# A change to a kernel

A Trainium2 kernel in Tile for eight cores. Each change is traced through the code before it is run; then its result is given, and at the end why.

## The inputs

From the reference program:

~~~python
D_MODEL = 2048
BATCH = 1
SEQ = 256
DEPTH = 1
EPS = 1e-6
BLOCK_Q = 128
CONV_WIDTH = D_MODEL // 2
CONV_GROUPS = 8
CONV_TAPS = 3
FOX_HEAD_DIM = 128
FOX_HEADS = (D_MODEL // 2) // FOX_HEAD_DIM
FOX_WIDTH = FOX_HEADS * FOX_HEAD_DIM
MEM_TOKENS = 256
MEM_HEADS = 4
MEM_HEAD_DIM = (D_MODEL // 2) // MEM_HEADS
MEM_WIDTH = MEM_HEADS * MEM_HEAD_DIM
N_BRANCHES = 3
D_FF = 4 * D_MODEL
IN_COLS = 3 * CONV_WIDTH + 3 * FOX_WIDTH + FOX_HEADS + MEM_WIDTH + N_BRANCHES * D_MODEL
kernel_name = "hybrid_gated_conv_fox_memxattn_block"
_drawn_inputs = setup_float32
def setup_float32(seed: int = 0) -> dict:
    key = jax.random.key(0)
    ks = jax.random.split(key, 20)
    f32 = jnp.float32
    def nrm(k, shape, fan_in):
        return jax.random.normal(k, shape, f32) * (fan_in ** -0.5)
    def gain(k, n):
        return 1.0 + 0.02 * jax.random.normal(k, (n,), f32)
    return {
        "x": jax.random.normal(ks[0], (BATCH, SEQ, D_MODEL), f32),
        "mem": jax.random.normal(ks[1], (BATCH, MEM_TOKENS, D_MODEL), f32),
        "norm1_g": gain(ks[2], D_MODEL),
        "w_in": nrm(ks[3], (D_MODEL, IN_COLS), D_MODEL),
        "b_f": jax.random.uniform(ks[4], (FOX_HEADS,), f32, minval=1.0, maxval=4.0),
        "conv_w": nrm(ks[5], (CONV_TAPS, CONV_WIDTH), CONV_TAPS),
        "fox_q_g": gain(ks[6], FOX_HEAD_DIM),
        "fox_k_g": gain(ks[7], FOX_HEAD_DIM),
        "mem_norm_g": gain(ks[8], D_MODEL),
        "w_mem_kv": nrm(ks[9], (D_MODEL, 2 * MEM_WIDTH), D_MODEL),
        "mem_q_g": gain(ks[10], MEM_HEAD_DIM),
        "mem_k_g": gain(ks[11], MEM_HEAD_DIM),
        "w_conv_out": nrm(ks[12], (CONV_WIDTH, D_MODEL), CONV_WIDTH),
        "w_fox_out": nrm(ks[13], (FOX_WIDTH, D_MODEL), FOX_WIDTH),
        "w_mem_out": nrm(ks[14], (MEM_WIDTH, D_MODEL), MEM_WIDTH),
        "w_out": nrm(ks[15], (D_MODEL, D_MODEL), D_MODEL),
        "norm2_g": gain(ks[16], D_MODEL),
        "w_up": nrm(ks[17], (D_MODEL, D_FF), D_MODEL),
        "w_down": nrm(ks[18], (D_FF, D_MODEL), D_FF),
    }
def setup_float32(seed=0):
    import zlib
    import numpy as np
    out = dict(_drawn_inputs(seed))
    spreads = {}
    factors = {'norm1_g': 2.925,
     'fox_q_g': 27.696,
     'fox_k_g': 32.698,
     'mem_norm_g': 8.0,
     'mem_q_g': 8.0,
     'mem_k_g': 8.0,
     'norm2_g': 13.016}
    for name, (base, spread) in spreads.items():
        noise = np.random.default_rng([zlib.crc32(name.encode()), seed]).standard_normal(out[name].shape)
        drawn = base * np.exp(spread * noise) if base else spread * noise
        out[name] = __import__('jax').numpy.asarray(drawn.astype(out[name].dtype))
    for name, factor in factors.items():
        out[name] = (out[name] * factor).astype(out[name].dtype)
    return out
def setup_inputs():
    return {k: jnp.asarray(v).astype(jnp.bfloat16) for k, v in setup_float32(0).items()}
~~~

## The kernel

This version passes the check below. Parts that the changes do not touch are left out, as marked.

~~~python
# ... lines 1 to 6 stand in the diff
ALU = mybir.AluOpType
AX = mybir.AxisListType
ENG = mybir.EngineType
G8 = [list(range(8))]
EPS = 1e-6
def input_shard_spec():
    return {
        "w_up": (None, C),
        "w_down": (C, None),
        "w_conv_out": (None, C),
        "w_fox_out": (None, C),
        "w_mem_out": (None, C),
        "w_out": (None, C),
        "conv_w": (None, C),
        "b_f": (C,),
    }
def kernel(tc, ins, outs):
    nc = tc.nc
    out = outs[0][0]
    with (
        tc.sbuf_pool(name="const", bufs=1) as cp,
        tc.sbuf_pool(name="w4", bufs=8) as w4,
        tc.sbuf_pool(name="w8", bufs=5) as w8,
        tc.sbuf_pool(name="wo", bufs=1) as wo,
        tc.sbuf_pool(name="act", bufs=1) as ap,
        tc.sbuf_pool(name="big", bufs=1) as bp,
        tc.sbuf_pool(name="tmp", bufs=2) as tp,
        tc.psum_pool(name="pmm", bufs=5) as pm,
        tc.psum_pool(name="ptr", bufs=3) as pt,
        tc.manual_schedule(engines={ENG.PE, ENG.SP, ENG.DVE, ENG.Activation}),
    ):
        def psum():
            return pm.tile([128, 512], F32, name="mm")
        def exchange(dst, src, stream, **pat):
            with tc.collective(replica_groups=G8, shared_outs=[dst], sems=1, stream=stream) as cc:
# ... lines 42 to 54 stand in the diff
            chain.append(d)
        xr = bp.tile([128, 6144], BF, name="xr", tag="raw")[:, 0:4096].rearrange("p (t c) -> p t c", t=2)
        for t in range(2):
            load(xr[:, t, :], x[t * 128:(t + 1) * 128, :])
        pid = nc.sync.partition_id()
        vpid = nc.vector.partition_id()
        rows = 0
        vrow = {}
        def vecload(tile, names):
            nonlocal rows
            r0 = rows
            for nm, n in names:
                src = ins[nm][:, :] if nm == "conv_w" else ins[nm][:].rearrange("(k p) -> k p", p=128)
                nc.sync.dma_start(out=tile[rows - r0:rows - r0 + n, :], in_=src)
                vrow[nm] = rows
# ... lines 70 to 102 stand in the diff
        for i in range(3):
            w = w8.tile([128, 16, 256], BF, name=f"wg{i}", tag="w8")
            for h in range(2):
                wslice(w[:, h * 8:(h + 1) * 8, :], W, pid * 256 + (7176 + i * 2048), 256, h * 8, h * 8 + 8)
            wg.append(w)
        wbo = []
        for nm in ("w_conv_out", "w_fox_out", "w_mem_out"):
            w = wo.tile([128, 8, 256], BF, name=nm + "_sb")
            load(w[:], ins[nm].rearrange("(k p) c -> p k c", p=128))
            wbo.append(w)
        wout = w8.tile([128, 16, 256], BF, name="wout", tag="w8")
        for h in range(2):
            load(wout[:, h * 8:(h + 1) * 8, :], ins["w_out"][h * 1024:(h + 1) * 1024].rearrange("(k p) c -> p k c", p=128))
        wup = []
        for i in range(4):
            w = w8.tile([128, 16, 256], BF, name=f"wup{i}", tag="w8")
            for h in range(2):
                load(w[:, h * 8:(h + 1) * 8, :], ins["w_up"][h * 1024:(h + 1) * 1024, i * 256:(i + 1) * 256].rearrange("(k p) c -> p k c", p=128))
            wup.append(w)
        wdn = []
        for i in range(8):
            w = w4.tile([128, 2048], BF, name=f"wdn{i}", tag="w4")
            load(w[:], ins["w_down"][i * 128:(i + 1) * 128, :])
            wdn.append(w)
        wz = cp.tile([128, 512], BF, name="wz")
        nc.vector.memset(wz[:], 0.0)
        dmy = cp.tile([128, 1], F32, name="dmy")
        nc.scalar.activation(dmy[:], wz[:, 0:1], ACT.Exp)
        ones_f = cp.tile([128, 256], F32, name="ones_f")
        nc.gpsimd.memset(ones_f[:], 1.0)
        idf = cp.tile([128, 128], F32, name="idf")
        nc.gpsimd.affine_select(out=idf[:], in_=ones_f[:, 0:128], pattern=[[1, 128]], compare_op=ALU.is_equal, fill=0.0, base=0, channel_multiplier=-1)
        mhalf = cp.tile([128, 4], F32, name="mhalf")
        nc.gpsimd.memset(mhalf[:], -0.5)
        oneb = cp.tile([128, 1], BF, name="oneb")
        nc.gpsimd.memset(oneb[:], 1.0)
        tri = cp.tile([128, 256], F32, name="tri")
        nc.gpsimd.affine_select(out=tri[:], in_=ones_f[:], pattern=[[1, 256]], compare_op=ALU.is_ge, fill=0.0, base=0, channel_multiplier=-1)
        cmask = cp.tile([128, 128], BF, name="cmask")
        nc.gpsimd.affine_select(out=cmask[:], in_=wz[:, 0:128], pattern=[[-1, 128]], compare_op=ALU.is_ge, fill=-1e30, base=0, channel_multiplier=1)
        idb = cp.tile([128, 128], BF, name="idb")
        nc.vector.tensor_copy(idb[:], idf[:])
        idh = cp.tile([128, 128], FP16, name="idh")
        nc.vector.tensor_copy(idh[:], idf[:])
        a2s = bp.tile([128, 8, 256], FP16, name="a2s", tag="e4a")
        nc.gpsimd.memset(a2s[:], 0.0)
        PT = tp.tile([128, 4, 128], BF, name="PT", bufs=1)
        nc.gpsimd.memset(PT[:, 2, :], 0.0)
        u = tp.tile([128, 258], F32, name="u", bufs=1)
        nc.gpsimd.memset(u[:, 0:2], 0.0)
        vc = cp.tile([128, 64], F32, name="vc")
        def warm(n):
            ps = psum()
            for j in range(n):
                nc.tensor.matmul(ps[:], wz[:, 0:128], wz[:], start=True, stop=True)
        def col(nm, i=0, n=1):
            j = vrow[nm] + i
# ... lines 160 to 238 stand in the diff
        nc.tensor.matmul(ps[:, 0:128], idb[:], cmask[:], start=False, stop=True)
        nc.tensor.matmul(ps[:, 128:256], spb[:, 0, :], tri[:, 0:128], start=True, stop=True)
        nc.tensor.matmul(ps[:, 256:384], spb[:, 0, :], tri[:, 128:256], start=True, stop=False)
        nc.tensor.matmul(ps[:, 256:384], spb[:, 1, :], tri[:, 0:128], start=False, stop=False)
# ... lines 243 to 253 stand in the diff
        def fill(n):
            while n > 0 and gstate[0] < len(gq_):
                b, i, sl = gq_[gstate[0]]
                w = sl.stop - sl.start
                if gstate[1] == 0:
                    gstate[2] = psum()
                k = gstate[1]
                nc.tensor.matmul(gstate[2][:, 0:w], wg[b][:, k, i * 128:(i + 1) * 128], hT[:, k, sl], start=k == 0, stop=k == 15)
                n -= 1
                gstate[1] += 1
                if gstate[1] == 16:
                    nc.scalar.activation(gt[:, i, b, sl], gstate[2][:, 0:w], ACT.Tanh, scale=0.5)
                    gstate[0] += 1
                    gstate[1] = 0
        yall = ap.tile([128, 3, 256], BF, name="y")
        sqf = tp.tile([128, 2, 256], BF, name="sqf", bufs=1)
        for i in (1, 0):
            nc.vector.tensor_tensor(sqf[:, i:i + 1, :], blk(3 + i), blk(3 + i), op=ALU.mult)
        gq = cp.tile([128, 1], F32, name="gq")
        nc.vector.tensor_scalar(gq[:], col("fox_q_g"), 1.0 / math.sqrt(128), None, ALU.mult)
        sps = psum()
        for j in range(4):
            nc.tensor.matmul(sps[:, j:j + 1], sqf[:, j // 2, (j % 2) * 128:(j % 2 + 1) * 128], oneb[:], start=True, stop=True)
        rfa = tp.tile([128, 4], F32, name="rfa", bufs=1)
        rf = cp.tile([128, 4], F32, name="r_fox")
        nc.vector.tensor_scalar(rfa[:], sps[:, 0:4], 1.0 / 128, EPS, ALU.mult, ALU.add)
        rpow(rf[:], rfa[:])
        qkT = ap.tile([128, 2, 256], FP16, name="qkT")
        nc.vector.tensor_scalar(qkT[:, 0:1, :], blk(3), gq[:], None, ALU.mult)
        vT = tp.tile([128, 256], FP16, name="vT", bufs=1)
        nc.vector.tensor_copy(vT[:].unsqueeze(1), blk(5))
        def bcast(r, js):
            rbs = []
            for j in js:
                rb = tp.tile([128, 128], F32, name="rb", bufs=2)
                nc.vector.tensor_scalar(rb[:], ones_f[:, 0:128], r[:, j:j + 1], None, ALU.mult)
                rbs.append(rb)
            kps = psum()
# ... lines 292 to 303 stand in the diff
        tps = pt.tile([128, 1024], FP16, name="tr")
        for t in range(2):
            nc.tensor.transpose(tps[:, t * 128:(t + 1) * 128], vT[:, t * 128:(t + 1) * 128], idh[:])
        nc.scalar.copy(vsb[:].rearrange("p a b -> p (a b)"), tps[:, 0:256])
        fill(6)
        def softmax(src, n, scale, P):
            mx = tp.tile([128, 1], F32, name="mx")
            nm = tp.tile([128, 1], F32, name="nm")
            sm = tp.tile([128, 1], F32, name="sm")
            rs = tp.tile([128, 1], F32, name="rsm")
            nc.vector.reduce_max(mx[:], src, axis=AX.X)
            if scale is None:
                nc.vector.tensor_scalar(nm[:], mx[:], -1.0, None, ALU.mult)
                nc.scalar.activation(P, src, ACT.Exp, bias=nm[:], accum_out=sm[:])
            else:
                nc.vector.tensor_scalar(nm[:], mx[:], scale, -1.0, ALU.mult, ALU.mult)
                nc.scalar.activation(P, src, ACT.Exp, bias=nm[:], scale=scale, accum_out=sm[:])
            def finish():
                nc.vector.reciprocal(rs[:], sm[:])
                nc.vector.tensor_scalar(P, P, rs[:], None, ALU.mult)
            return finish
        P0 = tp.tile([128, 128], BF, name="P0", bufs=1)
        P1 = tp.tile([128, 256], BF, name="P1", bufs=1)
        lps = psum()
        nc.tensor.matmul(lps[:, 128:384], qkT[:, 0, 128:256], qkT[:, 1, :], start=True, stop=True)
        nc.tensor.matmul(lps[:, 0:128], qkT[:, 0, 0:128], qkT[:, 1, 0:128], start=True, stop=True)
        L = ap.tile([128, 384], F32, name="L")
        nc.vector.scalar_tensor_tensor(L[:, 128:384], lps[:, 128:384], rf[:, 1:2], bias[:, 1:3, :].rearrange("p a b -> p (a b)"), ALU.mult, ALU.add)
        f1 = softmax(L[:, 128:384], 256, None, P1[:])
        nc.vector.scalar_tensor_tensor(L[:, 0:128], lps[:, 0:128], rf[:, 0:1], bias[:, 0, :], ALU.mult, ALU.add)
        f0 = softmax(L[:, 0:128], 128, None, P0[:])
        f1()
        f0()
        nc.vector.tensor_tensor(u[:, 2:258].unsqueeze(1), blk(1), blk(2), op=ALU.mult)
        cy = tp.tile([128, 256], F32, name="cy", bufs=1)
        nc.vector.tensor_scalar(cy[:], u[:, 2:258], col("conv_w", 2), None, ALU.mult)
        nc.vector.scalar_tensor_tensor(cy[:], u[:, 1:257], col("conv_w", 1), cy[:], ALU.mult, ALU.add)
        nc.vector.scalar_tensor_tensor(cy[:], u[:, 0:256], col("conv_w", 0), cy[:], ALU.mult, ALU.add)
        nc.vector.tensor_tensor(yall[:, 0, :].unsqueeze(1), blk(0), cy[:].unsqueeze(1), op=ALU.mult)
        fill(22)
        tps = pt.tile([128, 1024], BF, name="tr")
        nc.tensor.transpose(tps[:, 128:256], P1[:, 0:128], idb[:])
        nc.tensor.transpose(tps[:, 256:384], P1[:, 128:256], idb[:])
        nc.tensor.transpose(tps[:, 0:128], P0[:], idb[:])
        nc.vector.tensor_copy(PT[:, 0:2, :].rearrange("p a b -> p (a b)"), tps[:, 0:256])
        nc.vector.tensor_copy(PT[:, 3, :], tps[:, 256:384])
        fill(6)
        ps = psum()
        for m in range(2):
            nc.tensor.matmul(ps[:, 0:256], vsb[:, m, :], PT[:, 2 * m:2 * m + 2, :].rearrange("p a b -> p (a b)"), start=m == 0, stop=m == 1)
        nc.scalar.copy(yall[:, 1, :], ps[:, 0:256])
        evy = bp.tile([128, 6144], BF, name="evy", tag="raw")
# ... lines 356 to 408 stand in the diff
        for i in range(2):
            tps = pt.tile([128, 1024], BF, name="tr")
            for t in range(2):
                nc.tensor.transpose(tps[:, t * 128:(t + 1) * 128], xo[:, t, i * 128:(i + 1) * 128], idb[:])
            nc.scalar.copy(xoT[:, i, :], tps[:, 0:256])
        def fill_to(idx):
            n = 16 * (idx - gstate[0]) - gstate[1]
            fill(n)
# ... lines 417 to 424 stand in the diff
                ps = psum()
# ... lines 426 to 445 stand in the diff
            for i in range(2):
                ps = psum()
                for k in range(16):
                    nc.tensor.matmul(ps[:, 0:128], wout[:, k, i * 128:(i + 1) * 128], evg[t][:, k // 2, (k % 2) * 128:(k % 2 + 1) * 128], start=k == 0, stop=k == 15)
                nc.vector.scalar_tensor_tensor(x1[:, i, sl], ps[:, 0:128], 0.5, xoT[:, i, sl], ALU.mult, ALU.add)
                nc.vector.tensor_scalar(h2[t][:, i, :], x1[:, i, sl], g2o[:, i:i + 1], None, ALU.mult)
            exchange(evh[t], h2[t][:].rearrange("p i f -> p (i f)"), "cd"[t], **AG)
        fill_to(6)
        o_cf(0)
        o_mem(0)
        fill_to(8)
        o_cf(1)
        o_mem(1)
        w_out(0)
        warm(3)
        w_out(1)
        uT = bp.tile([128, 8, 256], BF, name="uT", tag="hT_x")
        og = ap.tile([128, 2, 256], BF, name="og")
        evo = bp.tile([128, 4096], BF, name="evo", tag="xn")
        nst = [0]
        def stream():
            nst[0] += 1
            return "bcdaef"[nst[0] % 6]
        def up(t, jj):
            sl = slice(t * 128, (t + 1) * 128)
            ps = psum()
            for j in (2 * jj, 2 * jj + 1):
                for k in range(16):
                    nc.tensor.matmul(ps[:, (j % 2) * 128:(j % 2 + 1) * 128], wup[jj][:, k, (j % 2) * 128:(j % 2 + 1) * 128], evh[t][:, k // 2, (k % 2) * 128:(k % 2 + 1) * 128], start=k == 0, stop=k == 15)
            rl = tp.tile([128, 2, 128], F32, name="rl")
            nc.scalar.activation(rl[:].rearrange("p a b -> p (a b)"), ps[:, 0:256], ACT.Relu)
            nc.vector.tensor_tensor(uT[:, 2 * jj:2 * jj + 2, sl], rl[:], rl[:], op=ALU.mult)
        up(0, 0)
        xsq = ap.tile([128, 2, 256], BF, name="xsq")
        nc.scalar.activation(xsq[:], x1[:], ACT.Square)
        sps = psum()
        for t in range(2):
            for i in range(2):
                nc.tensor.matmul(sps[:, t:t + 1], xsq[:, i, t * 128:(t + 1) * 128], oneb[:], start=i == 0, stop=i == 1)
        ssp = ap.tile([128, 2], F32, name="ssp")
        nc.vector.tensor_copy(ssp[:], sps[:, 0:2])
        x1t = ap.tile([128, 2, 256], F32, name="x1t")
        for t in range(2):
            tps = psum()
            for i in range(2):
                nc.tensor.transpose(tps[:, i * 128:(i + 1) * 128], x1[:, i, t * 128:(t + 1) * 128], idf[:])
            nc.scalar.copy(x1t[:, t, :], tps[:, 0:256])
        evs = ap.tile([128, 8, 2], F32, name="evs")
        exchange(evs[:], ssp[:], "a", **AG)
        up(0, 1)
        up(1, 0)
        up(1, 1)
        st = tp.tile([128, 2], F32, name="st", bufs=1)
        nc.vector.tensor_reduce(st[:], evs[:].rearrange("p r t -> p t r"), axis=AX.X, op=ALU.add)
        ms = cp.tile([128, 2], F32, name="ms")
        nc.vector.tensor_scalar(ms[:], st[:], 1.0 / 2048, EPS, ALU.mult, ALU.add)
        s2 = cp.tile([128, 2], F32, name="s2")
        nc.vector.reciprocal(s2[:], ms[:])
        for jj in (2, 3):
            for t in range(2):
                up(t, jj)
        def down(t, c0, cw, direct=False):
            sl = slice(t * 128, (t + 1) * 128)
            ps = psum()
            n = 8 * cw
            for j in range(8):
                nc.tensor.matmul(ps[:, 0:n], uT[:, j, sl], wdn[j][:].rearrange("p (s c) -> p s c", s=8)[:, :, c0:c0 + cw], start=j == 0, stop=j == 7)
            part = tp.tile([128, 512], BF, name="part", bufs=5)[:, 0:n].rearrange("p (s c) -> p s c", s=8)
            nc.scalar.copy(part.rearrange("p s c -> p (s c)"), ps[:, 0:n])
            pv = ps[:, 0:n].rearrange("p (s c) -> p s c", s=8)
            if direct:
                xs = tp.tile([128, cw], F32, name="xs", bufs=1)
                nc.vector.tensor_scalar(xs[:], x1t[:, t, c0:c0 + cw], ms[:, t:t + 1], None, ALU.mult)
                nc.vector.tensor_tensor(part[:, bass.ds(vpid, 1), :], pv[:, bass.ds(vpid, 1), :], xs[:].unsqueeze(1), op=ALU.add)
                evp = bp.tile([128, 8, n], BF, name="evd", tag="e4")
                exchange(evp[:], part.rearrange("p s c -> p (s c)"), stream(), **AG)
                def finish():
                    warm(5)
                    rps = psum()
                    for r in range(8):
                        nc.tensor.matmul(rps[:, 0:n], idb[:], evp[:, r, :], start=r == 0, stop=r == 7)
                    fin = tp.tile([128, 8, cw], BF, name="fin", bufs=1)
                    nc.vector.tensor_scalar(fin[:], rps[:, 0:n].rearrange("p (s c) -> p s c", s=8), s2[:, t:t + 1], None, ALU.mult)
                    nc.sync.dma_start(out=out[t * 128:(t + 1) * 128, :].rearrange("p (s c) -> p s c", s=8)[:, :, c0:c0 + cw], in_=fin[:])
                return finish
            evp = tp.tile([128, 512], BF, name="evp", bufs=5)[:, 0:n].rearrange("p (s c) -> p s c", s=8)
            exchange(evp, part, stream(), **A2A)
            def finish():
                sm = tp.tile([128, cw], F32, name=f"smr{cw}")
                nc.vector.tensor_reduce(sm[:], evp.rearrange("p r c -> p c r"), axis=AX.X, op=ALU.add)
                nc.vector.scalar_tensor_tensor(og[:, t, c0:c0 + cw], sm[:], s2[:, t:t + 1], x1t[:, t, c0:c0 + cw], ALU.mult, ALU.add)
            return finish
        def gather(t, c0, c1):
            dst = evo[:, t * 2048 + 8 * c0:t * 2048 + 8 * c1].rearrange("p (s c) -> p s c", s=8)
            exchange(dst, og[:, t, c0:c1], stream(), **AG)
            return lambda: nc.sync.dma_start(out=out[t * 128:(t + 1) * 128, :].rearrange("p (s c) -> p s c", s=8)[:, :, c0:c1], in_=dst)
# ... lines 542 to 560 left out
~~~

## The check

Each version is built for the chip and then run in the instruction-level simulator with its race detector on. The run must end, and the outputs must be finite and agree with the reference within bounds. A version can fail by a data race, a semaphore race, a deadlock, NaN or inf, wrong values, a read of memory that it has not written, or a refusal by the build. The simulator fills memory that was never written with NaN and refuses most reads of bytes that still belong to an earlier tile. Tile gives a tile its slot at its first write; tiles of one tag take their slots in the order in which the code first writes them, while other ready work may be reordered; a deadlock over slots is found when the kernel is built.

## Change 1, to the kernel above

~~~diff
--- before.py
+++ after.py
@@ -1,6 +1,7 @@
 import math
 import concourse.bass as bass
 from concourse import mybir
+from concourse.replica_groups import get_cc_xor_peer_info
 C = ("core_a", "core_b", "hbm")
 BF, FP16, F32 = mybir.dt.bfloat16, mybir.dt.float16, mybir.dt.float32
 ACT = mybir.ActivationFunctionType
@@ -42,13 +43,20 @@
                 (recv,) = cc.sems
                 inc = cc.remote_dma_broadcast_einops(dst, src, remote_sem=recv, **pat)
                 cc.wait_inc(recv, inc, acquire=[dst])
+        def pair_exchange(dst, src, stream):
+            with tc.collective(replica_groups=G8, shared_outs=[dst], sems=1, stream=stream) as cc:
+                (recv,) = cc.sems
+                for arm in tc.SwitchCoreId([ENG.Pool]):
+                    peer = get_cc_xor_peer_info(arm.logical, 1, node_id_4=arm.node_id_4)
+                    cc.remote_dma(dst, src, remote_sem=recv, pid=peer.peer_pid, routing_id=peer.peer_routing_id, dma_engine_mask=peer.peer_dma_mask)
+                cc.wait_inc(recv, 16, acquire=[dst])
         AG = dict(repeat="R p f -> S p R f")
         A2A = dict(rearrange="R p S f -> S p R f")
         x = ins["x"][0]
         mem = ins["mem"][0]
         W = ins["w_in"]
         chain = []
-        def load(out_, in_, depth=2):
+        def load(out_, in_, depth=3):
             d = nc.sync.dma_start(out=out_, in_=in_)
             if len(chain) >= depth:
                 tc.add_manual_dep(d.ins, chain[-depth].ins.name, mybir.DependencyInfo(mybir.DependencyClass.Sync, mybir.DependencyReason.DATA), reason="pace")
@@ -70,33 +78,32 @@
                 rows += n
         vecA = cp.tile([32, 128], BF, name="vecA")
         vecload(vecA, (("norm1_g", 16), ("mem_norm_g", 16)))
-        def wslice(tile, src, off, n, k0=0, k1=16, depth=2):
+        def wslice(tile, src, off, n, k0=0, k1=16, depth=3):
             load(tile, src[k0 * 128:k1 * 128, bass.ds(off, n)].rearrange("(k p) c -> p k c", p=128), depth)
         w6 = [w8.tile([128, 16, 256], BF, name=f"w6_{i}", tag="w8") for i in range(3)]
         def load6(i):
             for h in range(2):
                 wslice(w6[i][:, h * 8:(h + 1) * 8, :], W, pid * 768 + i * 256, 256, h * 8, h * 8 + 8)
         load6(0)
+        par = pid % 2
+        mr = bp.tile([128, 2, 1024], BF, name="mr", tag="e4")
+        load(mr[:], mem[:, bass.ds(par * 1024, 1024)].rearrange("(t p) c -> p t c", p=128))
         load6(1)
-        mr_t = bp.tile([128, 4096], BF, name="mr", tag="e4")
-        mr = mr_t[:].rearrange("p (t c) -> p t c", t=2)
-        for t in range(2):
-            load(mr[:, t, :], mem[t * 128:(t + 1) * 128, :])
         load6(2)
-        wf = wo.tile([128, 16, 8], BF, name="wf")
-        load(wf[:], W[:, 6144:6152].rearrange("(k p) c -> p k c", p=128))
+        def load4(src, off, name):
+            w = w4.tile([128, 8, 256], BF, name=name, tag="w4")
+            load(w[:], src[bass.ds(par * 1024, 1024), bass.ds(off, 256)].rearrange("(k p) c -> p k c", p=128))
+            return w
+        head = pid // 2
+        wmk = load4(ins["w_mem_kv"], head * 256, "wmk")
+        wf = wo.tile([128, 2, 8], BF, name="wf")
+        load(wf[:], W[bass.ds(pid * 256, 256), 6144:6152].rearrange("(k p) c -> p k c", p=128))
         vecB = cp.tile([32, 128], BF, name="vecB")
         bfc = cp.tile([128, 1], BF, name="bfc")
         vecload(vecB, (("norm2_g", 16), ("conv_w", 3), ("fox_q_g", 1), ("fox_k_g", 1), ("mem_q_g", 2), ("mem_k_g", 2)))
         nc.sync.dma_start(out=bfc[:], in_=ins["b_f"][:].partition_broadcast(128))
-        def load4(src, off, name):
-            w = w4.tile([128, 16, 128], BF, name=name, tag="w4")
-            for h in range(2):
-                wslice(w[:, h * 8:h * 8 + 8, :], src, off, 128, h * 8, h * 8 + 8)
-            return w
-        wmq = load4(W, pid * 128 + 6152, "wmq")
-        wmk = load4(ins["w_mem_kv"], pid * 128, "wmk")
-        wmv = load4(ins["w_mem_kv"], pid * 128 + 1024, "wmv")
+        wmv = load4(ins["w_mem_kv"], head * 256 + 1024, "wmv")
+        wmq = load4(W, head * 256 + 6152, "wmq")
         xo = ap.tile([128, 2, 256], BF, name="xo")
         load(xo[:], x[:, bass.ds(pid * 256, 256)].rearrange("(t p) c -> p t c", p=128))
         wg = []
@@ -160,79 +167,103 @@
             return vc[:, j:j + n]
         def rpow(dst, a):
             nc.gpsimd.tensor_tensor(dst, a, mhalf[:, 0:dst.shape[-1]], op=ALU.pow)
-        def norm(raw, nm):
-            xn = bp.tile([128, 2, 2048], FP16, name="xn", tag="xn")
-            ss = tp.tile([128, 4], F32, name="ss")
-            a = tp.tile([128, 2], F32, name="ssa")
-            r = cp.tile([128, 2], F32, name="r_" + nm)
-            for t in range(2):
-                nc.scalar.activation(xn[:, t, 0:1024].bitcast(BF), raw[:, t, 0:1024], ACT.Square, accum_out=ss[:, 2 * t:2 * t + 1])
-                nc.vector.scalar_tensor_tensor(xn[:, t, 1024:2048].bitcast(BF), raw[:, t, 1024:2048], 1.0, raw[:, t, 1024:2048], ALU.mult, ALU.mult, accum_out=ss[:, 2 * t + 1:2 * t + 2])
-                nc.vector.tensor_scalar(a[:, t:t + 1], ss[:, 2 * t:2 * t + 1], ss[:, 2 * t + 1:2 * t + 2], 2048 * EPS, ALU.add, ALU.add)
-                rpow(r[:, t:t + 1], a[:, t:t + 1])
-            for t in range(2):
-                for h in range(2):
-                    sl = slice(h * 1024, (h + 1) * 1024)
-                    nc.vector.tensor_scalar(xn[:, t, sl], raw[:, t, sl], r[:, t:t + 1], math.sqrt(2048), ALU.mult, ALU.mult)
-            return xn
-        def transposed(xn, gname, nm):
-            hT = bp.tile([128, 16, 256], FP16, name="hT_" + nm, tag="hT_" + nm)
-            for t in range(2):
-                sl = slice(t * 128, (t + 1) * 128)
-                for h in range(2):
-                    ps = pt.tile([128, 1024], FP16, name="tr")
-                    for k in range(8):
-                        nc.tensor.transpose(ps[:, k * 128:(k + 1) * 128], xn[:, t, (h * 8 + k) * 128:(h * 8 + k + 1) * 128], idh[:])
-                    if h == 0:
-                        nc.vector.tensor_tensor(hT[:, 0:8, sl], ps[:].rearrange("p (k q) -> p k q", k=8), col(gname, 0, 8).unsqueeze(2).to_broadcast([128, 8, 128]), op=ALU.mult)
-                    else:
-                        for k in range(8):
-                            nc.scalar.mul(hT[:, 8 + k, sl], ps[:, k * 128:(k + 1) * 128], col(gname, 8 + k))
-            return hT
+        def diag(r, nm):
+            d = cp.tile([128, 128], FP16, name=nm)
+            nc.gpsimd.tensor_scalar(d[:], idf[:], r, math.sqrt(2048), ALU.mult, ALU.mult)
+            return d
+        def transposed(hT, raw, t, dg, g, banks):
+            sl = slice(t * 128, (t + 1) * 128)
+            for h, eng in enumerate(banks):
+                ps = psum() if eng == "v" else pt.tile([128, 512], F32, name="tr")
+                for k in range(4):
+                    nc.tensor.matmul(ps[:, k * 128:(k + 1) * 128], raw[:, t, (h * 4 + k) * 128:(h * 4 + k + 1) * 128], dg[:], start=True, stop=True)
+                if eng == "v":
+                    nc.vector.tensor_tensor(hT[:, h * 4:h * 4 + 4, sl], ps[:].rearrange("p (k q) -> p k q", k=4), g[:, h * 4:h * 4 + 4].unsqueeze(2).to_broadcast([128, 4, 128]), op=ALU.mult)
+                else:
+                    for k in range(4):
+                        nc.scalar.mul(hT[:, h * 4 + k, sl], ps[:, k * 128:(k + 1) * 128], g[:, h * 4 + k:h * 4 + k + 1])
         def vtrans(tile, n, j0):
             vps = pt.tile([128, 1024], BF, name="tr")
             nc.tensor.transpose(vps[:, 0:n], tile[0:n, :], idb[0:n, 0:n])
             nc.scalar.copy(vc[:, j0:j0 + n], vps[:, 0:n])
         warm(10)
-        xn = norm(xr, "x")
+        junk = bp.tile([128, 2, 2048], BF, name="junk", tag="xn")
+        ss = tp.tile([128, 4], F32, name="ss", bufs=1)
+        ssa = tp.tile([128, 4], F32, name="ssa", bufs=1)
+        rx = cp.tile([128, 2], F32, name="rx")
+        dgx = []
+        for t in range(2):
+            nc.scalar.activation(junk[:, t, 0:1024], xr[:, t, 0:1024], ACT.Square, accum_out=ss[:, 2 * t:2 * t + 1])
+            nc.vector.scalar_tensor_tensor(junk[:, t, 1024:2048], xr[:, t, 1024:2048], 1.0, xr[:, t, 1024:2048], ALU.mult, ALU.mult, accum_out=ss[:, 2 * t + 1:2 * t + 2])
+            nc.vector.tensor_scalar(ssa[:, t:t + 1], ss[:, 2 * t:2 * t + 1], ss[:, 2 * t + 1:2 * t + 2], 2048 * EPS, ALU.add, ALU.add)
+            rpow(rx[:, t:t + 1], ssa[:, t:t + 1])
+            dgx.append(diag(rx[:, t:t + 1], f"dgx{t}"))
         vtrans(vecA, 32, 0)
-        hT = transposed(xn, "norm1_g", "x")
+        hT = bp.tile([128, 16, 256], FP16, name="hT", tag="hT_x")
+        for t in range(2):
+            transposed(hT, xr, t, dgx[t], col("norm1_g", 0, 16), ("vvss", "vvvs")[t])
         def proj(i):
             ps = psum()
             for k in range(16):
                 nc.tensor.matmul(ps[:, 0:256], w6[i // 2][:, k, (i % 2) * 128:(i % 2 + 1) * 128], hT[:, k, :], start=k == 0, stop=k == 15)
             nc.vector.tensor_copy(a2s[:, bass.ds((vpid * 6 + i) % 8, 1), :], ps[:, 0:256].unsqueeze(1))
-        for i in range(4):
-            proj(i)
-        mn = norm(mr, "m")
+        proj(0)
+        vpar = vpid % 2
+        ssm = ap.tile([128, 2], F32, name="ssm")
+        ssr = ap.tile([128, 2], F32, name="ssr")
+        for t in range(2):
+            nc.scalar.activation(junk[:, t, 0:1024], mr[:, t, :], ACT.Square, accum_out=ssm[:, t:t + 1])
+        pair_exchange(ssr[:], ssm[:], "p0")
+        hTf = tp.tile([128, 2, 256], FP16, name="hTf", bufs=1)
+        nc.vector.tensor_copy(hTf[:], hT[:, bass.ds(vpid * 2, 2), :])
+        gm = cp.tile([128, 8], F32, name="gm")
+        nc.vector.tensor_copy(gm[:], vc[:, bass.ds(vpar * 8 + 16, 8)])
+        proj(1)
+        hTh = bp.tile([128, 8, 256], FP16, name="hTh", tag="hTh")
+        nc.vector.tensor_copy(hTh[:], hT[:, bass.ds(vpar * 8, 8), :])
+        proj(2)
+        rmem = cp.tile([128, 2], F32, name="rmem")
+        nc.vector.tensor_tensor(ssa[:, 0:2], ssm[:], ssr[:], op=ALU.add)
+        nc.vector.tensor_scalar(ssa[:, 2:4], ssa[:, 0:2], 2048 * EPS, None, ALU.add)
+        rpow(rmem[:], ssa[:, 2:4])
+        dgm = [diag(rmem[:, t:t + 1], f"dgm{t}") for t in range(2)]
+        fps = psum()
+        for t in range(2):
+            for k in range(2):
+                nc.tensor.matmul(fps[:, t * 8:(t + 1) * 8], hTf[:, k, t * 128:(t + 1) * 128], wf[:, k, :], start=k == 0, stop=k == 1)
+        fpart = ap.tile([128, 16], F32, name="fpart")
+        nc.scalar.copy(fpart[:], fps[:, 0:16])
+        evf = ap.tile([128, 8, 16], F32, name="evf")
+        proj(3)
+        mT = bp.tile([128, 8, 256], FP16, name="mT", tag="hT_m")
+        for t in range(2):
+            transposed(mT, mr, t, dgm[t], gm[:], "vs")
+        exchange(evf[:], fpart[:], "b", **AG)
         proj(4)
-        mT = transposed(mn, "mem_norm_g", "m")
         proj(5)
         evx = bp.tile([128, 8, 256], FP16, name="evx", tag="e4b")
         exchange(evx[:], a2s[:], "a", **A2A)
         def blk(T):
             return evx[:, bass.ds(((vpid + 8 * T) * 43) // 256, 1), :]
         vtrans(vecB, 25, 32)
-        fps = psum()
-        for t in range(2):
-            for k in range(16):
-                nc.tensor.matmul(fps[:, t * 8:(t + 1) * 8], hT[:, k, t * 128:(t + 1) * 128], wf[:, k, :], start=k == 0, stop=k == 15)
-        f8 = tp.tile([128, 2, 8], F32, name="f8", bufs=1)
+        f8 = tp.tile([128, 16], F32, name="f8", bufs=1)
         fz = tp.tile([128, 2], F32, name="fz", bufs=1)
         sp = tp.tile([128, 2], F32, name="sp", bufs=1)
-        nc.vector.tensor_copy(f8[:].rearrange("p a b -> p (a b)"), fps[:, 0:16])
-        for t in range(2):
-            nc.vector.tensor_tensor(fz[:, t:t + 1], f8[:, t, bass.ds(vpid, 1)], bfc[:], op=ALU.add)
+        nc.vector.tensor_reduce(f8[:], evf[:].rearrange("p r f -> p f r"), axis=AX.X, op=ALU.add)
+        for t in range(2):
+            nc.vector.tensor_tensor(fz[:, t:t + 1], f8[:, bass.ds(vpid + t * 8, 1)], bfc[:], op=ALU.add)
         nc.scalar.activation(sp[:], fz[:], ACT.Softplus, scale=-1.0)
         nc.scalar.activation(dmy[:], sp[:, 0:1], ACT.Exp, scale=0.0)
         spb = ap.tile([128, 2, 128], F32, name="spb")
         for t in range(2):
             nc.vector.tensor_scalar(spb[:, t, :], ones_f[:, 0:128], sp[:, t:t + 1], None, ALU.mult)
-        pay = ap.tile([128, 512], FP16, name="pay")
+        pay = ap.tile([128, 1280], FP16, name="pay")
+        rcv = ap.tile([128, 1280], FP16, name="rcv")
         ps = psum()
-        for k in range(16):
-            nc.tensor.matmul(ps[:, 0:256], wmq[:, k, :], hT[:, k, :], start=k == 0, stop=k == 15)
-        nc.scalar.copy(pay[:, 0:256], ps[:, 0:256])
+        for i in range(2):
+            for k in range(8):
+                nc.tensor.matmul(ps[:, i * 256:(i + 1) * 256], wmk[:, k, i * 128:(i + 1) * 128], mT[:, k, :], start=k == 0, stop=k == 7)
+        nc.scalar.copy(pay[:, 256:768], ps[:])
         bias = ap.tile([128, 3, 128], F32, name="bias")
         ps = psum()
         nc.tensor.matmul(ps[:, 0:128], spb[:, 0, :], tri[:, 0:128], start=True, stop=False)
@@ -243,11 +274,10 @@
         nc.tensor.matmul(ps[:, 256:384], idb[:], cmask[:], start=False, stop=True)
         nc.scalar.copy(bias[:].rearrange("p a b -> p (a b)"), ps[:, 0:384])
         ps = psum()
-        for k in range(16):
-            nc.tensor.matmul(ps[:, 0:256], wmk[:, k, :], mT[:, k, :], start=k == 0, stop=k == 15)
-        nc.scalar.copy(pay[:, 256:512], ps[:, 0:256])
-        evm = bp.tile([128, 8, 512], FP16, name="evm", tag="e4")
-        exchange(evm[:], pay[:], "b", **AG)
+        for t in range(2):
+            for k in range(8):
+                nc.tensor.matmul(ps[:, t * 256:(t + 1) * 256], mT[:, k, t * 128:(t + 1) * 128], wmv[:, k, :], start=k == 0, stop=k == 7)
+        nc.scalar.copy(pay[:, 768:1280], ps[:])
         gt = ap.tile([128, 2, 3, 256], FP16, name="gt")
         gq_ = [(b, i, slice(0, 256)) for b in range(2) for i in range(2)] + [(2, i, slice(t * 128, (t + 1) * 128)) for t in range(2) for i in range(2)]
         gstate = [0, 0, None]
@@ -292,12 +322,15 @@
             for n, rb in enumerate(rbs):
                 nc.tensor.matmul(kps[:, n * 128:(n + 1) * 128], rb[:], idf[:], start=True, stop=True)
             return kps
-        vm = ap.tile([128, 2, 128], BF, name="vm")
-        ps = psum()
-        for t in range(2):
-            for k in range(16):
-                nc.tensor.matmul(ps[:, t * 128:(t + 1) * 128], mT[:, k, t * 128:(t + 1) * 128], wmv[:, k, :], start=k == 0, stop=k == 15)
-        nc.scalar.copy(vm[:].rearrange("p a b -> p (a b)"), ps[:, 0:256])
+        mqps = psum()
+        for i in range(2):
+            for k in range(8):
+                nc.tensor.matmul(mqps[:, i * 256:(i + 1) * 256], wmq[:, k, i * 128:(i + 1) * 128], hTh[:, k, :], start=k == 0, stop=k == 7)
+        mqv = mqps[:].rearrange("p (i f) -> p i f", i=2)
+        qown = ap.tile([128, 2, 128], FP16, name="qown")
+        nc.vector.tensor_copy(pay[:, 0:256].rearrange("p (i f) -> p i f", i=2), mqv[:, :, bass.ds(128 - vpar * 128, 128)])
+        pair_exchange(rcv[:], pay[:], "p1")
+        nc.vector.tensor_copy(qown[:], mqv[:, :, bass.ds(vpar * 128, 128)])
         rbc = bcast(rf, (2, 3))
         nc.vector.scalar_tensor_tensor(qkT[:, 1, :], blk(4).rearrange("p o f -> p (o f)"), col("fox_k_g"), rbc[:, 0:256], ALU.mult, ALU.mult)
         vsb = ap.tile([128, 2, 128], BF, name="vsb")
@@ -356,53 +389,53 @@
         evcf = evy[:, 0:4096].rearrange("p (r b f) -> p r b f", r=8, b=2)
         evym = evy[:, 4096:6144].rearrange("p (r f) -> p r f", r=8)
         exchange(evcf.rearrange("p r b f -> p r (b f)"), yall[:, 0:2, :].rearrange("p b f -> p (b f)"), "c", **AG)
-        base = (vpid // 2) * 2
-        qk2 = ap.tile([128, 2, 512], FP16, name="qk2")
-        sq = ap.tile([128, 2, 512], BF, name="sq")
-        nc.vector.tensor_copy(qk2[:], evm[:, bass.ds(base, 2), :])
-        nc.vector.tensor_tensor(sq[:], qk2[:], qk2[:], op=ALU.mult)
+        qk = ap.tile([128, 768], FP16, name="qk")
+        sq = ap.tile([128, 768], BF, name="sq")
+        vm = ap.tile([128, 2, 256], BF, name="vm")
+        nc.vector.tensor_tensor(qk[:, 256:768], pay[:, 256:768], rcv[:, 256:768], op=ALU.add)
+        nc.vector.tensor_tensor(qk[:, 0:256], qown[:].rearrange("p i f -> p (i f)"), rcv[:, 0:256], op=ALU.add)
+        nc.vector.tensor_tensor(sq[:], qk[:], qk[:], op=ALU.mult)
+        qv = qk[:, 0:256].rearrange("p (i f) -> p i f", i=2)
+        kv = qk[:, 256:768].rearrange("p (i f) -> p i f", i=2)
+        sqq = sq[:, 0:256].rearrange("p (i f) -> p i f", i=2)
+        sqk = sq[:, 256:768].rearrange("p (i f) -> p i f", i=2)
         fill(4)
         sps = psum()
-        for j in range(4):
+        for j in range(3):
             for h in range(2):
-                nc.tensor.matmul(sps[:, j:j + 1], sq[:, h, j * 128:(j + 1) * 128], oneb[:], start=h == 0, stop=h == 1)
-        rma = tp.tile([128, 4], F32, name="rma", bufs=1)
+                nc.tensor.matmul(sps[:, j:j + 1], sqq[:, h, :] if j == 0 else sqk[:, h, (j - 1) * 128:j * 128], oneb[:], start=h == 0, stop=h == 1)
+        rma = tp.tile([128, 3], F32, name="rma", bufs=1)
         rm = cp.tile([128, 4], F32, name="r_mem")
-        nc.vector.tensor_scalar(rma[:], sps[:, 0:4], 1.0 / 256, EPS, ALU.mult, ALU.add)
-        rpow(rm[:], rma[:])
-        qkm = ap.tile([128, 2, 512], FP16, name="qkm")
+        nc.vector.tensor_scalar(rma[:], sps[:, 0:3], 1.0 / 256, EPS, ALU.mult, ALU.add)
+        rpow(rm[:, 0:3], rma[:])
+        qm = ap.tile([128, 2, 128], FP16, name="qm")
+        km = ap.tile([128, 2, 256], FP16, name="km")
         for h in range(2):
-            nc.vector.tensor_scalar(qkm[:, h, 0:256], qk2[:, h, 0:256], col("mem_q_g", h), 1.0 / 16.0, ALU.mult, ALU.mult)
+            nc.vector.tensor_scalar(qm[:, h, :], qv[:, h, :], col("mem_q_g", h), 1.0 / 16.0, ALU.mult, ALU.mult)
+        nc.vector.tensor_tensor(vm[:].rearrange("p t f -> p (t f)"), pay[:, 768:1280], rcv[:, 768:1280], op=ALU.add)
         fill(10)
-        kps = bcast(rm, (2, 3))
+        kps = bcast(rm, (1, 2))
         for h in range(2):
-            nc.vector.scalar_tensor_tensor(qkm[:, h, 256:512], qk2[:, h, 256:512], col("mem_k_g", h), kps[:, 0:256], ALU.mult, ALU.mult)
+            nc.vector.scalar_tensor_tensor(km[:, h, :], kv[:, h, :], col("mem_k_g", h), kps[:, 0:256], ALU.mult, ALU.mult)
         fill(6)
         lps = psum()
-        for t in range(2):
-            for h in range(2):
-                nc.tensor.matmul(lps[:, t * 256:(t + 1) * 256], qkm[:, h, t * 128:(t + 1) * 128], qkm[:, h, 256:512], start=h == 0, stop=h == 1)
-        fin, Pm = [], []
-        for t in range(2):
-            Pm.append(tp.tile([128, 256], BF, name="Pm"))
-            fin.append(softmax(lps[:, t * 256:(t + 1) * 256], 256, rm[:, t:t + 1], Pm[t][:]))
-        fin[0]()
-        fin[1]()
+        for h in range(2):
+            nc.tensor.matmul(lps[:, 0:256], qm[:, h, :], km[:, h, :], start=h == 0, stop=h == 1)
+        Pm = tp.tile([128, 256], BF, name="Pm", bufs=1)
+        softmax(lps[:, 0:256], 256, rm[:, 0:1], Pm[:])()
         fill(18)
-        MT = tp.tile([128, 2, 2, 128], BF, name="MT", bufs=1)
+        MT = tp.tile([128, 2, 128], BF, name="MT", bufs=1)
         tps = pt.tile([128, 1024], BF, name="tr")
-        for t in range(2):
-            for m in range(2):
-                nc.tensor.transpose(tps[:, (t * 2 + m) * 128:(t * 2 + m + 1) * 128], Pm[t][:, m * 128:(m + 1) * 128], idb[:])
-        for t in range(2):
-            nc.vector.tensor_copy(MT[:, :, t, :], tps[:, t * 256:t * 256 + 256].rearrange("p (m q) -> p m q", m=2))
+        for m in range(2):
+            nc.tensor.transpose(tps[:, m * 128:(m + 1) * 128], Pm[:, m * 128:(m + 1) * 128], idb[:])
+        nc.vector.tensor_copy(MT[:].rearrange("p m q -> p (m q)"), tps[:, 0:256])
         fill(4)
         mps = psum()
-        for m in range(2):
-            nc.tensor.matmul(mps[:, 0:256], vm[:, m, :], MT[:, m, :, :].rearrange("p a b -> p (a b)"), start=m == 0, stop=m == 1)
+        for i in range(2):
+            for m in range(2):
+                nc.tensor.matmul(mps[:, i * 128:(i + 1) * 128], vm[:, m, i * 128:(i + 1) * 128], MT[:, m, :], start=m == 0, stop=m == 1)
         nc.scalar.copy(yall[:, 2, :], mps[:, 0:256])
         exchange(evym, yall[:, 2, :], "d", **AG)
-        gleft = lambda: sum(1 for _ in range(0))
         xoT = ap.tile([128, 2, 256], F32, name="xoT")
         g2o = cp.tile([128, 2], F32, name="g2o")
         nc.vector.tensor_copy(g2o[:], vc[:, bass.ds(vpid * 2 + vrow["norm2_g"], 2)])
@@ -417,8 +450,6 @@
         mg = [ap.tile([128, 2, 128], BF, name=f"mg{t}") for t in range(2)]
         evg = [bp.tile([128, 8, 256], BF, name=f"evg{t}", tag="e4" + "ab"[t]) for t in range(2)]
         oacc = tp.tile([128, 2, 2, 128], F32, name="oacc", bufs=1)
-        o2 = tp.tile([128, 2, 2, 2, 128], F32, name="o2", bufs=1)
-        om = tp.tile([128, 2, 2, 128], F32, name="om", bufs=1)
         def o_cf(t):
             sl = slice(t * 128, (t + 1) * 128)
             for i in range(2):
@@ -426,20 +457,22 @@
                 for b in range(2):
                     for k in range(8):
                         nc.tensor.matmul(ps[:, b * 128:(b + 1) * 128], wbo[b][:, k, i * 128:(i + 1) * 128], evcf[:, k, b, sl], start=k == 0, stop=k == 7)
-                nc.vector.scalar_tensor_tensor(o2[:, t, i], gt[:, i, 0:2, sl], 1.0, ps[:, 0:256].rearrange("p (b f) -> p b f", b=2), ALU.add, ALU.mult)
-                nc.vector.tensor_tensor(oacc[:, t, i, :], o2[:, t, i, 0, :], o2[:, t, i, 1, :], op=ALU.add)
+                o2 = tp.tile([128, 2, 128], F32, name="o2")
+                nc.vector.scalar_tensor_tensor(o2[:], gt[:, i, 0:2, sl], 1.0, ps[:, 0:256].rearrange("p (b f) -> p b f", b=2), ALU.add, ALU.mult)
+                nc.vector.tensor_tensor(oacc[:, t, i, :], o2[:, 0, :], o2[:, 1, :], op=ALU.add)
         def o_mem(t):
             sl = slice(t * 128, (t + 1) * 128)
             for i in range(2):
                 ps = psum()
                 for k in range(8):
-                    nc.tensor.matmul(ps[:, 0:128], wbo[2][:, k, i * 128:(i + 1) * 128], evym[:, k, sl], start=k == 0, stop=k == 7)
-                nc.vector.scalar_tensor_tensor(om[:, t, i, :], gt[:, i, 2, sl], 1.0, ps[:, 0:128], ALU.add, ALU.mult)
-                nc.vector.tensor_tensor(mg[t][:, i, :], om[:, t, i, :], oacc[:, t, i, :], op=ALU.add)
+                    nc.tensor.matmul(ps[:, 0:128], wbo[2][:, k, i * 128:(i + 1) * 128], evym[:, 2 * (k // 2) + t, (k % 2) * 128:(k % 2 + 1) * 128], start=k == 0, stop=k == 7)
+                om = tp.tile([128, 128], F32, name="om")
+                nc.vector.scalar_tensor_tensor(om[:], gt[:, i, 2, sl], 1.0, ps[:, 0:128], ALU.add, ALU.mult)
+                nc.vector.tensor_tensor(mg[t][:, i, :], om[:], oacc[:, t, i, :], op=ALU.add)
             exchange(evg[t][:], mg[t][:].rearrange("p i f -> p (i f)"), "ab"[t], **AG)
         x1 = ap.tile([128, 2, 256], F32, name="x1")
         h2 = [ap.tile([128, 2, 128], BF, name=f"h2{t}") for t in range(2)]
-        evhb = bp.tile([128, 2, 8, 256], BF, name="evh", tag="hT_m")
+        evhb = bp.tile([128, 2, 8, 256], BF, name="evh", tag="evh")
         evh = [evhb[:, t] for t in range(2)]
         def w_out(t):
             sl = slice(t * 128, (t + 1) * 128)
~~~

### Trace

1. The diff, hunk by hunk.
 - Import of `get_cc_xor_peer_info`; new `pair_exchange` on streams "p0" and "p1"; `load` and `wslice` depth 2→3.
 - Loads: `mr` holds half the channels (tag "e4"); `wf` is [128,2,8]; `load4` makes [128,8,256] tiles, in the order wmk, wmv, wmq.
 - Norms: `norm` is replaced by `diag` matmuls; `hT` (tag "hT_x"), `junk` ("xn"), `hTf`, `hTh` (new tag), `mT` of 8 blocks ("hT_m").
 - Forget gate: partial sums `fpart`, all-gathered into `evf` on stream "b".
 - Memory projections: `pay` and `rcv` [128,1280]; `evm` goes.
 - Memory attention: one head and one query tile per core; `evym` is indexed by head and tile.
 - `o2` and `om` become per-trip tiles; `evh` gets its own tag.

2. Does raising the load depth release an unsafe write? The added edge is only pacing; tile waits protect the data. For tag "w4", wmk, wmv, wmq and wdn0..4 fill eight slots, and wdn5..7 take the slots of those three. SP's later loads wait for their readers, and none of those readers needs a wdn tile. For "w8", w6_0..2, wg0 and wg1 fill five; wg2 needs proj(1) done, wout needs proj(3), wup0 needs proj(5), and wup1..3 need the gate matmuls. `wmq` and `xo` are queued before wg. No slot cycle follows.

3. Is the diagonal product the normalised transpose? `raw[:, t, chunk]` is stationary, [token, channel]; `dg[:]` is moving, [token, token]. The output at [channel c, token q] is raw[q,c]·r[q]·√2048. `r` is (sum+2048·EPS)^-0.5, so the product is x/rms. BF against FP16 operands also occurs in `proj`, w6 against hT. Each bank takes 4×128 fp32 columns, 2048 bytes, exactly one bank; each group is one matmul with start=True and nothing accumulates later, so clearing the bank's bits loses nothing (the Trainium skill, PSUM page: bits, not data, are cleared).

4. Are all blocks of `hT` written? "vvss" gives h=0..3, blocks 0–3, 4–7, 8–11, 12–15; "vvvs" also four. For `mT`, "vs" gives blocks 0–7, its whole size. The v path evacuates by VectorE with one PSUM input and an SBUF broadcast; the s path uses ScalarE with an fp32 [128,1] scale. GpSimd's `diag` reads `idf` and `r` from SBUF and writes SBUF, so it touches no PSUM.

5. The memory statistics: `ssm[:, t]` sums squares over 1024 own channels; the partner's sum arrives in `ssr`. Cores 2j and 2j+1 are peers under XOR 1, and their `par` values are 0 and 1, so the two halves are complementary. `ssa[:, 0:2]` is their sum and `ssa[:, 2:4]` adds 2048·EPS; both columns are written before `rpow`. The earlier rpow read of `ssa[:, 0:2]` is a tracked tile read, so the overwrite waits. `gm` takes vc columns 16..23 or 24..31; `vecA` rows 16..31 are mem_norm_g and `vtrans(vecA, 32, 0)` is issued earlier. The values match the half that was loaded.

6. Can `pair_exchange` be met by a wrong increment or land early? Each core executes one arm, sends once to its one peer, and `recv` is claimed per collective. The wait is `cc.wait_inc(recv, 16, acquire=[dst])`; the DMA page of the Trainium skill says a DMA counts to its full 16 only after all its data landed. `ssr` and `rcv` are each a destination once, in tiles of their own, listed in `shared_outs`. Readers of both follow the acquire. No second sender exists for either.

7. Do the two cores of a pair wait on each other in a ring? p0 depends on `mr` and `ssm`, neither of which waits on the peer. p1 depends on `pay`, which needs `mT`, hence p0. Between them "b" and "a" depend on `hT` and local projections; every core runs the same order. Pool's rpow and diag for memory follow p0 and precede "b" in program order. No ring closes.

8. The forget gate: `wf` holds W rows pid·256..+255 as two 128 blocks, and `hTf` copies hT blocks 2·vpid and 2·vpid+1, the same channels. `fps` columns are t·8+head. `evf` is [128,8,16]; the reduce over r gives [128,16] in F32; the read at vpid+8t picks the core's own head: core 0 reads 0 and 8, core 7 reads 7 and 15. In range, and no low-precision accumulation.

9. `pay` contents: columns 256:768 hold k as (i, 256 tokens), 768:1280 hold v as (t, 256 channels), and 0:256 the query tile sent away. Each product runs k=0..7 over half the channels; `load4` rows start at par·1024, `hTh` blocks at vpar·8, and `mT` is built from the same half. For par 0 the slice `128 - vpar*128` sends tokens 128..255 and `qown` keeps 0..127; for par 1 it sends 0..127 and keeps 128..255. The peer's `rcv[:, 0:256]` is therefore the other partial of the kept tile. All 1280 columns are written before `pair_exchange(rcv[:], pay[:], "p1")`: two ScalarE copies and one VectorE copy. Column offsets head·256 + 6152 end at 7176, where wg's range begins.

10. Attention: `sps` columns 0..2 hold q, then k tokens 0–127, then 128–255. `rpow(rm[:, 0:3], rma[:])` uses mhalf of width 3 of 4; `bcast(rm, (1, 2))` reads written columns; column 3 of `rm` is never read. Logits are qm against km over h=0,1 in one group; softmax uses scale rm[:,0:1], as the q norm was left out of qm. `MT` [mem token, m, q] against `vm` [mem token, m, channel] gives mps [channel, q] at i·128. The i groups are disjoint columns run one after the other, so the second start clears only bits of a finished group.

11. Is the gathered layout read consistently? Rank 2·head+par contributes f = i·128+q. `o_mem(t)` reads rank 2·(k//2)+t, columns (k%2)·128: k=0 is rank t, i=0; k=3 is rank 2+t, i=1; k=7 is rank 6+t, i=1. Channel block k is head k//2, half k%2, matching `wbo[2][:, k, ...]`. All correct.

12. Reused slots: `mr` frees "e4" after the matmuls that build `mT`, `evd` takes it only much later, and `mT` shares with nobody now that `evh` is on its own tag. `junk` is before `evo` on "xn". `om` and `o2` rotate over two slots, each consumed within its trip. `rcv`, `hTh` and `evh` add about 15 KB, while half of `mT`, `evm` pressure, qk2, qkm, `o2` and FP16 sums shrink; the growth is small.

13. Precision: partial sums in FP16 are of order ten, far below overflow, and k and q are normalised after the sum. The fp16 diagonal replaces an fp16 rounding of xn. No widening of the error beyond the passing level is visible.

14. No fault is found. The riskiest new access is the peer's write of `rcv`, closed by `cc.wait_inc(recv, 16, acquire=[dst])`. What remains is builder behaviour around `SwitchCoreId` and the register expressions, which the printed lines do not contradict. The forecast is a pass.

Verdict before the run: it passes the check (chance of passing: 77 in 100).

### Result

The version passed the check.

## Why change 1 passed

A near version failed with a semaphore race:

~~~text
concourse.bass_interp.WorkerRaceCondition: Worker process crashed during simulation: 2 (exit code 1), 3 (exit code 1), 4 (exit code 1), 5 (exit code 1), 6 (exit code 1), 8 (exit code 1)
[cut]
~~~

From that version to this one:

~~~diff
--- before.py
+++ after.py
@@ -44,6 +44,6 @@
                 inc = cc.remote_dma_broadcast_einops(dst, src, remote_sem=recv, **pat)
                 cc.wait_inc(recv, inc, acquire=[dst])
-        def pair_exchange(dst, src):
-            with tc.collective(replica_groups=G8, shared_outs=[dst], sems=1, stream="pair") as cc:
+        def pair_exchange(dst, src, stream):
+            with tc.collective(replica_groups=G8, shared_outs=[dst], sems=1, stream=stream) as cc:
                 (recv,) = cc.sems
                 for arm in tc.SwitchCoreId([ENG.Pool]):
@@ -214,5 +214,5 @@
         for t in range(2):
             nc.scalar.activation(junk[:, t, 0:1024], mr[:, t, :], ACT.Square, accum_out=ssm[:, t:t + 1])
-        pair_exchange(ssr[:], ssm[:])
+        pair_exchange(ssr[:], ssm[:], "p0")
         hTf = tp.tile([128, 2, 256], FP16, name="hTf", bufs=1)
         nc.vector.tensor_copy(hTf[:], hT[:, bass.ds(vpid * 2, 2), :])
@@ -330,5 +330,5 @@
         qown = ap.tile([128, 2, 128], FP16, name="qown")
         nc.vector.tensor_copy(pay[:, 0:256].rearrange("p (i f) -> p i f", i=2), mqv[:, :, bass.ds(128 - vpar * 128, 128)])
-        pair_exchange(rcv[:], pay[:])
+        pair_exchange(rcv[:], pay[:], "p1")
         nc.vector.tensor_copy(qown[:], mqv[:, :, bass.ds(vpar * 128, 128)])
         rbc = bcast(rf, (2, 3))
~~~

The riskiest place is the use of `pair_exchange` twice in one kernel, for `ssr` and later for `rcv`. Each use has a peer core raise this core's `recv`. The arrival of that increment is only declared here: `cc.wait_inc(recv, 16, acquire=[dst])` holds later accesses of `dst`, not the engines (a settled fact of the tools).

In the near version both uses carry `stream="pair"`. The run ended in `WorkerRaceCondition`, reported as a semaphore race, in workers 2, 3, 4, 5, 6 and 8. The only differing lines give the two exchanges separate streams, "p0" and "p1". So sharing one stream is what broke it. The message is cut and names no pair. Likely the two exchanges met on one semaphore, and nothing that the detector accepts ordered the second exchange's remote increment after the first one's wait or after the increments which that wait counted; by the settled rule it reports an increment that is ordered after neither.

The data do order the second send: `pay` needs `mT`, which needs `rmem` and so `ssr`. That holds a core's own second send behind its own first receipt. That chain alone does not show that the other six cores of `G8` have passed their first wait.

With `stream=stream` and the arguments "p0" and "p1", which no other printed call uses, the exchanges no longer share a stream, and the run passed.

On a chip. No chip run of this version is shown, and a pass in the simulator leaves that open.

The trace in hindsight. Step 6 decided the matter, but only partly. It rests on "`recv` is claimed per collective" and on separate destination tiles; the near version also calls `tc.collective` with `sems=1` twice, on separate tiles, and raced. What keeps the exchanges apart is the separate streams, which step 1 lists and step 6 never uses.

Step 12 is right where it says "`rcv`, `hTh` and `evh` add about 15 KB": per partition they take 2560, 4096 and 8192 bytes, 14848 in all, which is 14.5 KiB, so the count stands as a round figure; its "half of `mT`" is right, 8192 to 4096 bytes.

The pass settles the doubt in step 14 about `SwitchCoreId` and the register expressions, for the build and the simulator only.

To carry over. When a change calls one point-to-point exchange helper twice, check whether both calls use the same stream: separate destination tiles and one `tc.collective` per call did not keep them apart here.
